# Gated convolution layer followed by three-branch attention over a paged cache

A Trainium2 kernel in raw Bass, and a series of changes to it. Each change is traced through the code, then its result is given.

The kernel gives each engine its own program inside one `nc.Block()` and orders them with explicit semaphores; `Chain` objects add waits between dependent instructions of one engine. The sync engine streams weights into a four-slot ring, the scalar and GpSimd engines split them into high and low parts in `w_hi` and `w_lo`, and the tensor engine multiplies them granule by granule into PSUM and counts `w_used`. The vector and scalar engines do the norms, the convolution, the rotary step, the softmax and the gating, mostly in loops of eight, two or three trips. Most working buffers are slices of one SBUF tensor, `big`, whose columns are reused by successive phases. Most constants arrive, with the page table and `w_cmp`, by 13 DMAs counted on `consts_in`, after which the vector engine prepares `own`, `w2` and `tri`.

## The inputs

The reference program's inputs, by name, type and shape:

~~~text
x_prompt: float32 [1, 256, 2048]
x_sample: float32 [8, 8, 2048]
state_conv: float32 [1, 8, 2, 2048]
cache_kv: float32 [160, 128, 4, 4, 128]
state_win: float32 [8, 512, 2, 4, 128]
page_table: int32 [8, 16]
g_a: float32 [1, 2048]
w_in_a: float32 [1, 2048, 8192]
conv_w: float32 [1, 3, 2048]
w_out_a: float32 [1, 2048, 2048]
g_kv: float32 [2048]
w_kv: float32 [2048, 3072]
g_k: float32 [3, 128]
w_cmp: float32 [64, 2, 4]
g_b: float32 [1, 2048]
w_qz: float32 [1, 2048, 8240]
g_q: float32 [1, 128]
w_out_b: float32 [1, 2048, 2048]
~~~

## The kernel

This version passes the check below. Parts that the changes do not touch are left out, as marked.

~~~python
from contextlib import ExitStack
import numpy as np
import concourse.bass as bass
import concourse.mybir as mybir
F32 = mybir.dt.float32
FR = mybir.dt.float32r
BF16 = mybir.dt.bfloat16
I32 = mybir.dt.int32
ACT = mybir.ActivationFunctionType
ALU = mybir.AluOpType
AX = mybir.AxisListType
P = 128
D = 2048
KT = D // P
NP = 256
B, T = 8, 8
NS = B * T
NT = NP + NS
H, G = 16, 4
HD = 128
PAST, PAGE, BLK, WIN = 2048, 128, 64, 512
N_SEL = 16
NPG = PAST // PAGE
NBK = PAST // BLK
PBK = NP // BLK
MID = NBK - 2
KEEP = N_SEL - 3
EPS = 1e-6
NEG = -1e30
SCALE = HD ** -0.5
UNIT = 256
GATES = 3 * H
WS = 4
WSZ = KT // 4 * UNIT
GK = 2
GSZ = GK * UNIT
GPS = WSZ // GSZ
HS = 4
HALF = KT // 2 // GK
ZS = 2
CS = 2
CPG = 4
TPP = CPG * PAGE // P
GROUPS = NPG // CPG
VS = 5
VSZ = 2 * G * HD
TOK = ((0, P), (P, P), (NP, NS))
class Chain:
    def __init__(self, eng, sem):
        self.eng, self.sem, self.base, self.n = eng, sem, 0, 0
    def __call__(self, ins):
        self.n += 1
        ins.then_inc(self.sem, 1)
        self.eng.wait_ge(self.sem, self.base + self.n)
    def enter(self, i, per):
        self.start, self.per = self.base + self.n, per
        self.base, self.n = i * per + self.start, 0
    def leave(self, trips):
        assert self.n == self.per, (self.n, self.per)
        self.base, self.n = self.start + trips * self.per, 0
T_USES = ([("keys", c, g) for c in range(2) for g in range(G)] + [("probs_win", 0, 0)]
# ... lines 62 to 64 left out
NTU = len(T_USES)
assert NTU % 2 == 0
CHUNKS = 1 + PAST // 512
NSU = CHUNKS + 4
NMU = 11
KEY_USE = (0, 2, 4, 8, 10)
VWIN_USE, VSEL_USE, V_USES = 6, 12, 20
def build(nc, ins, consts, outs, scratch):
# ... lines 73 to 76 left out
    with ExitStack() as ctx:
        def sem(name):
            return ctx.enter_context(nc.semaphore(name))
        ps = ctx.enter_context(nc.psum_tensor("ps", [P, 8, 512], F32))
        def sb(name, *shape, dt=F32):
            return ctx.enter_context(nc.sbuf_tensor(name, [P, *shape], dt))
# ... lines 83 to 95 left out
        WRING = 7168
# ... lines 97 to 100 left out
        BIG = 30480
        big = sb("big", BIG)
        class Region:
            def __init__(self, lo, hi):
                self.at, self.hi = lo, hi
            def take(self, *shape):
                n = int(np.prod(shape))
                v = big[:, self.at:self.at + n]
                self.at += n
                assert self.at <= self.hi, ("region", self.at, self.hi)
                if len(shape) > 1:
                    names = "abcd"[:len(shape)]
                    v = v.rearrange(f"p ({' '.join(names)}) -> p {' '.join(names)}", **dict(zip(names, shape)))
                return v
# ... lines 115 to 118 left out
        VLO = WSZ + 2048
        assert ZS * GSZ <= WSZ and VLO + (VS - 1) * VSZ <= WRING and VLO + VSZ >= WS * WSZ
        vslot = [wring[:, VLO + s * VSZ:VLO + (s + 1) * VSZ].rearrange("p (k c) -> p k c", k=2) for s in range(VS - 1)]
        XLO = BIG - KT * NT
        xT = big[:, XLO:BIG].rearrange("p (k t) -> p k t", k=KT)
        rstd = big[:, XLO - NT:XLO]
        keep = Region(0, BIG)
        qS = keep.take(B, H * T)
        qP = keep.take(H, NP)
        kTs = keep.take(2, G, NT)
        vts = keep.take(2, 3, G * HD)
        pcK = keep.take(G, PBK)
        pcV = keep.take(G, HD)
        tmp = Region(keep.at, XLO - NT)
        kro = tmp.take(G, NT)
        vto, kto = tmp.take(3, 3, G * HD), tmp.take(3, 3, G * HD)
        HEADS = tmp.at
        raw, sq, rs, kn, ra = (tmp.take(2, NT) for _ in range(5))
        wgt = wring[:, WS * WSZ:WS * WSZ + KT * GATES].rearrange("p (k c) -> p k c", c=GATES)
        wg_hi, wg_lo = (w[:].rearrange("p h k c -> p (h k c)")[:, 0:KT * GATES].rearrange("p (k c) -> p k c", c=GATES)
                        for w in (w_hi, w_lo))
        hnf_b = [big[:, a:a + 2 * NT].rearrange("p (k t) -> p k t", t=NT) for a in range(HEADS, HEADS + 8 * NT, 2 * NT)]
        gd = kro[:, 0, :]
        early = Region(0, XLO - NT)
        yT = early.take(KT, NT)
        pgs = early.take(CS, CPG, 2 * G * HD)
        pg = [pgs[:, s] for s in range(CS)]
        xin = big[:, KT * NT:KT * NT + 3 * D].rearrange("p (t d) -> p t d", t=3)
        cpad = early.take(2, NP + 2)
        spad = early.take(2, B, T + 2)
        csb = early.take(2, NT)
        ssum = big[:, early.at:early.at + 4 * NT].rearrange("p (q t) -> p q t", q=4)
        ez, bc = (early.take(2, NT) for _ in range(2))
        stT = early.take(KT, 2 * B)
        cso = early.take(KT, 2 + 2 * B)
        kcs = early.take(HD)
        xsq = early.take(KT, NT)
        small = yT.rearrange("p k t -> p (k t)")
        vecs, stin = small[:, 0:P], small[:, P:P + D]
        trif = small[:, P + D:P + D + MID * MID].rearrange("p (j i) -> p j i", i=MID)
# ... lines 159 to 163 left out
        LATE = main.at
        KTb = main.take(G, 512)
        Pp = KTb.rearrange("p g k -> p (g k)")[:, 0:4 * 384].rearrange("p (a q) -> p a q", a=4)
        S = main.take(WIN + NS + PAST + NS)
        PT = [main.take(4, P) for _ in range(2)]
# ... lines 169 to 176 left out
        qst = main.take(2, NP)
        qSb = main.take(H * T)
        vcst, kcst = main.take(HD), main.take(P)
        msb = main.take(P)
        pcm, psc, bmask = main.take(P), main.take(NBK), main.take(NBK)
        pcT = main.take(H * T)
        pcTp = main.take(2, NP)
        pcs = main.take(4, PBK)
        stat = main.take(64)
        otmp = main.take(2, NP)
        vslot.append(main.take(2, VSZ // 2))
        late = Region(LATE, XLO)
        oTs = late.take(H, NS)
        oadd = late.take(H, NS)
        xst = [late.take(2, NT) for _ in range(2)]
        ysb = [late.take(3, UNIT) for _ in range(2)]
        WN, SL, SN = WIN, WIN + NS, WIN + NS + PAST
        CS_BANKS = (5, 6, 7, 3)
        KT_BANKS, VT_BANKS = (2, 3, 1), (6, 7, 0)
        x_in, misc_in, consts_in = [sem("x_in0"), sem("x_in1")], sem("misc_in"), sem("consts_in")
        w2_zero, w2_done, consts_used = sem("w2_zero"), sem("w2_done"), sem("consts_used")
        tp_full, tpd_free, tpa_free = sem("tp_full"), sem("tpd_free"), sem("tpa_free")
        vec_full, vec_out = sem("vec_full"), sem("vec_out")
        sq_out, sum_out, sum_full, var_out, sd_out, hn_out = (sem(n) for n in (
            "sq_out", "sum_out", "sum_full", "var_out", "sd_out", "hn_out"))
        w_full, w_used = [sem(f"w_full{s}") for s in range(WS)], sem("w_used")
        wait_carrier = sem("wait_carrier")
        hi_out, split_out, hn_raw, hn_hid = sem("hi_out"), sem("split_out"), sem("hn_raw"), sem("hn_hid")
        z_full = [sem(f"z_full{s}") for s in range(ZS)]
        v_full, v_used = [sem(f"v_full{s}") for s in range(VS)], sem("v_used")
        pg_full, pg_used = [sem(f"pg_full{s}") for s in range(CS)], sem("pg_used")
        c_out, h_used, e_out, zc_used, b_used, y_out = (sem(n) for n in (
            "c_out", "h_used", "e_out", "zc_used", "b_used", "y_out"))
        kc_out, vc_out = sem("kc_out"), sem("vc_out")
        kct_full, kct_out = sem("kct_full"), sem("kct_out")
        cs_full, cs_out = sem("cs_full"), sem("cs_out")
        x1_out = sem("x1_out")
        dchain, achain = sem("dchain"), sem("achain")
        cs_store, x1_store, kv_store, wcopy = (sem(n) for n in ("cs_store", "x1_store", "kv_store", "wcopy"))
        sqr_out, hs_full, hv_out, hsd_out, rope_out, kcp_out = (sem(n) for n in (
            "sqr_out", "hs_full", "hv_out", "hsd_out", "rope_out", "kcp_out"))
        kt_full, kt_out, vt_out = sem("kt_full"), sem("kt_out"), sem("vt_out")
        pc_full, pc_out, pv_full, pv_out, vts_out = (sem(n) for n in ("pc_full", "pc_out", "pv_full", "pv_out", "vts_out"))
        wg_in, wg_out, g_full, ge_out, gd_out, gates_out = (sem(n) for n in ("wg_in", "wg_out", "g_full", "ge_out", "gd_out", "gates_out"))
        gb_full, gb_used = sem("gb_full"), sem("gb_used")
        st_sample, st_prompt = sem("st_sample"), sem("st_prompt")
        t_full, t_free = sem("t_full"), sem("t_free")
        s_full, s_free, m_full, m_free = sem("s_full"), sem("s_free"), sem("m_full"), sem("m_free")
        ze_out, zu_free = sem("ze_out"), sem("zu_free")
        cexp_in, cexp_out, wexp_in, wexp_out, sexp_in, sexp_out, pexp_in, pexp_out = (sem(n) for n in (
            "cexp_in", "cexp_out", "wexp_in", "wexp_out", "sexp_in", "sexp_out", "pexp_in", "pexp_out"))
        p_ready, rank_out, pp_ready, os_full = sem("p_ready"), sem("rank_out"), sem("pp_ready"), sem("os_full")
        x1_back = sem("x1_back")
        ots_out, xst_out, y_full, y_free = sem("ots_out"), sem("xst_out"), sem("y_full"), sem("y_free")
        y_stored = [sem("y_stored0"), sem("y_stored1")]
        U_MIX, U_KV, U_QUERY, U_OUT = 64, 80, 104, 120
        G_Z = U_OUT * HALF
        ZG = 3 * KT // GK
        G_OUT = G_Z + B * ZG
        HDALL = H * HD
        def wload(sp, w, half, col, use, n):
            col = sp.snap(col)
            for q in range(2):
                s, row = (2 * n + q) % WS, (2 * half + q) * D // 4
                sp.wait_ge(split_out, use * HALF + GPS * (q + 1))
                sp.sem_inc(wait_carrier, 1)
                sp.dma_start(slot[s], w[row:row + D // 4, bass.ds(col, UNIT)]
                             .rearrange("(k p) c -> p k c", p=P)).then_inc(w_full[s], 16)
        def empty_t(eng, copy, n, i):
            kind, c, g = T_USES[n]
            bank = 4 + n % 2
            if kind == "keys":
                eng.wait_ge(*((s_full, i * NSU + c) if c else (m_full, i * NMU + 1)))
            eng.wait_ge(t_full, i * NTU + n + 1)
            four = ps[:, bank, :].rearrange("p (a q) -> p a q", a=4)
# ... lines 252 to 262 left out
        NORM_A, MIXED, NORM_KV, NORM_B, GATED = range(1, 6)
        RAWS = (NORM_A, NORM_KV, NORM_B)
        PIECES = KT // GK
        piece = lambda q: slice(GK * q, GK * q + GK)
        def normed(buf):
            return lambda q: [((slice(None), piece(q)), buf[q % len(buf)])]
        def mixed(q):
            return [((slice(None), piece(q)), yT[:, piece(q)])]
        def gated(q):
            return [((slice(None), piece(q), slice(0, NP)), qP[:, piece(q)]),
                    ((slice(None), piece(q), slice(NP, NT)), oTs[:, piece(q)])]
        SMAX, SSUM = 52, 56
        N_CONSTS = 13
        block = ctx.enter_context(nc.Block())
        @block.sync
        def _(sp):
            sp.dma_start(ident[:], consts["ident"]).then_inc(x_in[0], 16)
            for half in range(2):
                cols = slice(half * D // 2, (half + 1) * D // 2)
                for tt, (t0, n) in enumerate(TOK[:2]):
                    sp.dma_start(xin[:, tt, cols], x_prompt[0, t0:t0 + n, cols]).then_inc(x_in[half], 16)
                sp.dma_start(xin[0:NS, 2, cols], x_sample.rearrange("b t d -> (b t) d")[:, cols]).then_inc(x_in[half], 16)
            sp.dma_start(ones[:], consts["ones"]).then_inc(x_in[1], 16)
            sp.dma_start(vecs[0:16, :], g_a.rearrange("l (k p) -> (l k) p", p=P)).then_inc(misc_in, 16)
            sp.dma_start(vecs[16:32, :], g_kv.rearrange("(k p) -> k p", p=P)).then_inc(misc_in, 16)
            sp.dma_start(vecs[32:48, :], g_b.rearrange("l (k p) -> (l k) p", p=P)).then_inc(misc_in, 16)
            sp.dma_start(vecs[48:96, :], conv_w.rearrange("l w (k p) -> (l w k) p", p=P)).then_inc(misc_in, 16)
            sp.dma_start(vecs[96:99, :], g_k).then_inc(misc_in, 16)
            sp.dma_start(vecs[99:100, :], g_q).then_inc(misc_in, 16)
            sp.dma_start(stin[0:2 * B, :], state_conv.rearrange("l b w d -> (l b w) d")).then_inc(misc_in, 16)
            for half in range(2):
                wload(sp, w_in_a[0], half, D, half, half)
            for t, name in ((group, "group"), (causal, "causal"), (cosT, "cosT"), (sinT, "sinT"),
                            (newmask, "newmask"), (winmask, "winmask"), (trif, "tri"), (pcmask, "pcmask"), (pckeep, "pckeep"),
                            (csb[:, 1, 0:P // (BLK // TPP)], "inblk")):
                sp.dma_start(t if name in ("tri", "inblk") else t[:], consts[name]).then_inc(consts_in, 16)
            sp.dma_start(ptab[0:1, :], page_table.rearrange("(o b) n -> o (b n)", o=1)).then_inc(consts_in, 16)
            for lo in (0, BLK):
                sp.dma_start(csb[lo:lo + BLK, 0, 0:2 * G], w_cmp.rearrange("l c g -> l (c g)")).then_inc(consts_in, 16)
            sp.wait_ge(consts_in, 16 * N_CONSTS)
            def conv_step(i, first):
                for n in range(8):
                    quarter, half = (1, 2, 3, 0)[n // 2], n % 2
                    if not (first and n < 2):
                        wload(sp, w_in_a[0], half, i * UNIT + quarter * D, i * 8 + n, n)
                    if first and n == 0:
                        sp.wait_ge(tp_full, KT)
                    if n % 2 == 0:
                        q = n // 2
                        for k in range(CPG):
                            page = sp.value_load(ptab[0:1, bass.ds(i * NPG + q * CPG + k, 1)], min_val=0, max_val=cache_kv.shape[0] - 1)
                            if k == 0:
                                sp.wait_ge(pg_used, i * GROUPS + q + 1)
                            sp.dma_start(pg[q % CS][:, k, :], cache_kv[bass.ds(page, 1), :, 0:2].rearrange(
# ... lines 317 to 323 left out
            def window_copy(b):
                sp.dma_start(win_s[bass.ds(b, 1), 0:WIN - T].rearrange("o l c g d -> o (l c g d)"),
                             state_win[bass.ds(b, 1), T:WIN].rearrange("o l c g d -> o (l c g d)")).then_inc(wcopy, 16)
# ... lines 327 to 336 left out
            def zload(i, use):
                u, kk, s = use // 8, use % 8, use % ZS
                col = sp.snap(i * UNIT + (1 + u) * HDALL)
                sp.wait_ge(split_out, i * ZG + (G_Z + WS * GPS - ZS + use + 1))
                sp.dma_start(zslot[s], w_qz[0, kk * GK * P:(kk + 1) * GK * P, bass.ds(col, UNIT)]
                             .rearrange("(k p) c -> p k c", p=P)).then_inc(z_full[s], 16)
# ... lines 343 to 363 left out
            def gload(i, u):
                row = sp.snap(i * 2 + u * H)
                if u or not isinstance(i, int):
                    sp.wait_ge(gb_used, i * 3 + u)
                sp.dma_start(gbc, gates_dram[bass.ds(row, 2), :].rearrange("(o h) t -> o h t", o=1)
                             .to_broadcast([P, 2, NT])).then_inc(gb_full, 16)
            def main_step(i, first):
                for c in range(CHUNKS):
# ... lines 372 to 417 left out
        def _(pool):
# ... lines 419 to 433 left out
            def rest_of(g, raw, h):
                pool.wait_ge(hi_out, g + 1)
                nc.gpsimd.tensor_tensor(w_lo[:, h], raw, as_f32(w_hi[:, h]), ALU.subtract).then_inc(split_out, 1)
            def split(g, raw, h):
                pool.wait_ge(w_used, g + 1)
                pool.sem_inc(wait_carrier, 1)
                nc.gpsimd.tensor_scalar(w_hi[:, h], raw, 1.0, 0.0, ALU.mult, ALU.add).then_inc(hi_out, 1)
                rest_of(g, raw, h)
            def rests(lo, hi):
                with pool.Fori(lo * HALF // (WS * GPS), hi * HALF // (WS * GPS)) as j:
                    for g in range(WS * GPS):
                        rest_of(j * (WS * GPS) + g, slot[g // GPS][:, g % GPS * GK:(g % GPS + 1) * GK, :], g % HS)
# ... lines 446 to 449 left out
            def zsplit(i, n):
                pool.wait_ge(z_full[n % ZS], i * (16 * ZG // ZS) + 16 * (n // ZS + 1))
                split(i * ZG + (G_Z + n), zslot[n % ZS], n % HS)
            def stage_sample(i):
                nc.gpsimd.tensor_copy(vcst, vcN[:, bass.ds(i, 1)].rearrange("p o d -> p (o d)")).then_inc(st_sample, 1)
                nc.gpsimd.tensor_copy(kcst, kcT[:, bass.ds(i, 1)].rearrange("p o n -> p (o n)")).then_inc(st_sample, 1)
                nc.gpsimd.tensor_copy(qSb, qS[:, bass.ds(i, 1), :].rearrange("p o c -> p (o c)")).then_inc(st_sample, 1)
# ... lines 457 to 471 left out
            for n in range(HS):
                zsplit(0, n)
            pool.wait_ge(rope_out, 15)
            pool.wait_ge(vts_out, 2)
            pool.wait_ge(pv_out, 1)
# ... lines 477 to 494 left out
        def _(pe):
            def mm(out, lhsT, rhs, start=True, stop=True, **kw):
                return nc.tensor.matmul(out, lhsT, rhs, start=start, stop=stop, **kw)
            def tr(out, in_):
                n = in_.shape[0]
                return nc.tensor.transpose(out, in_, ident[0:n, 0:n])
# ... lines 501 to 515 left out
            def sum_partitions(n, bank):
                for q in range(4):
                    pe.wait_ge(sum_out, 4 * (n - 1) + q + 1)
                    last = mm(ps[:, bank, 0:NT], ones[:], ssum[:, q, :], start=q == 0, stop=q == 3)
                last.then_inc(sum_full, 1)
            sum_partitions(1, 4)
            def products(out, w, x, start, stop):
                (wh, wl), (xh, xl) = w, x
                mm(out, wh, xh, start=start, stop=False, skip_group_check=True)
                mm(out, wh, xl, start=False, stop=False, skip_group_check=True)
                return mm(out, wl, xh, start=False, stop=stop, skip_group_check=True)
            def granule(g, k, c):
                return w_hi[:, g % HS, k, c], w_lo[:, g % HS, k, c]
            def split_wait(g):
                pe.wait_ge(split_out, g + (WS * GPS + 1))
# ... lines 531 to 590 left out
            def head_sums(q):
                pe.wait_ge(sqr_out, 2 + q + 1)
                mm(ps[:, 4, 0:NT], ones[:], sq[:, 0, :])
                mm(ps[:, 5, 0:NT], ones[:], sq[:, 1, :]).then_inc(hs_full, 1)
# ... lines 595 to 656 left out
            with pe.Fori(0, B) as i:
                t_at = [0]
                def t_bank(known_free=False):
                    n = t_at[0]
                    t_at[0] += 1
                    if not known_free:
                        pe.wait_ge(t_free, i * NTU + n + 1)
                    return 4 + n % 2
                def t_emptied(kind, c, g):
                    pe.wait_ge(t_free, i * NTU + T_USES.index((kind, c, g)) + 3)
                def m_bank(n):
                    pe.wait_ge(m_free, i * NMU + n)
# ... lines 669 to 690 left out
                def scores(c):
                    pe.wait_ge(s_free, i * NSU + c + 1)
                    for g in range(G):
                        t_emptied("keys", c, g)
                        last = mm(ps[32 * g:32 * g + 32, 6, :], qSb[:, 32 * g:32 * g + 32], KTb[:, g, :])
                        if g == 0:
                            last.then_inc(v_used, 1)
                    last.then_inc(s_full, 1)
# ... lines 699 to 710 left out
                def pv_new(br):
                    for g in range(G):
                        last = mm(ps[32 * g:32 * g + 32, 7, 0:HD], PTn[0:NS, br, 32 * g:32 * g + 32],
                                  vts[0:NS, br, 2, g * HD:(g + 1) * HD], start=False, stop=True, skip_group_check=True)
                    last.then_inc(m_full, 1)
                def prompt_scores(qt, t):
                    pe.wait_ge(s_free, i * NSU + CHUNKS + qt * 2 + t + 1)
                    nk = (qt + 1) * P
                    for br in range(2):
                        last = mm(ps[:, 6, br * 256:br * 256 + nk], qst[:, t, qt * P:(qt + 1) * P],
                                  kTs[:, br, bass.ds(i // 2, 1), 0:nk].rearrange("p o k -> p (o k)"))
                    last.then_inc(s_full, 1)
# ... lines 723 to 778 left out
                for c in range(5):
                    if c < 4:
                        pe.wait_ge(sexp_out, i * 5 + (c + 1 if c < 3 else 5))
                    bank = t_bank(c == 4)
                    if c < 4:
# ... lines 784 to 856 left out
        def _(dve):
# ... lines 858 to 867 left out
            def rest(q, n, src):
                dve.wait_ge(hn_hid, PIECES * (n - 1) + q + 1)
                for d, x in src(q):
                    ins = v.tensor_tensor(hn_lo[d], x, as_f32(hn_hi[d]), ALU.subtract)
                ins.then_inc(hn_out, 1)
# ... lines 873 to 882 left out
                                                     scalar=vecT[:, gcol + kt:gcol + kt + 1], in1=rstd, op0=ALU.mult, op1=ALU.mult)
                    ins.then_inc(hn_raw, 1)
            def sum_squares(n, q):
                dve.wait_ge(sq_out, 4 * (n - 1) + q + 1)
                v.tensor_reduce(ssum[:, bass.ds(q, 1), :].rearrange("p o t -> p (o t)"),
                                xsq[:, bass.ds(q * 4, 4), :].rearrange("p k t -> p t k"), AX.X, ALU.add).then_inc(sum_out, 1)
            def norm(n, bank, gcol, filling):
                dve.wait_ge(sum_full, n)
                v.tensor_scalar(rstd, ps[:, bank, 0:NT], 1.0 / D, EPS, ALU.mult, ALU.add).then_inc(var_out, 1)
                dve.wait_ge(sd_out, n)
                link(v.reciprocal(rstd, rstd))
                scale_rows(filling, gcol, hnf)
            for q in range(4):
                sum_squares(1, q)
            dve.wait_ge(vec_out, 2)
            norm(1, 4, 0, NORM_A)
            dve.wait_ge(consts_in, 16 * N_CONSTS)
            dve.wait_ge(w2_zero, 1)
            pair = csb[:, 1, 0:2 * G].rearrange("p (g n) -> p g n", n=2)
            link(v.tensor_tensor(csb[:, 1, 2 * G:3 * G], pair[:, :, 0], pair[:, :, 1], ALU.add))
            link(v.tensor_scalar(own[:].rearrange("p (g n) -> p g n", n=NBK), csb[:, 1, 2 * G:3 * G].unsqueeze(2).to_broadcast([P, G, NBK]),
                                 -NEG, NEG, ALU.mult, ALU.add))
            for n, lo in enumerate((0, BLK)):
                v.tensor_copy(w2[lo:lo + BLK, :, :, n].rearrange("p c g -> p (c g)"), csb[lo:lo + BLK, 0, 0:2 * G]).then_inc(w2_done, 1)
            v.tensor_copy(tri[:], trif).then_inc(consts_used, 1)
            with dve.Fori(0, B) as i:
                link.enter(i, 6)
                done = lambda u: dve.wait_ge(w_used, (i * 8 + (1 + 2 * u + 2)) * HALF)
                done(1)
                dve.wait_ge(c_out, i + 1)
                v.tensor_tensor(cpad[:, :, 2:], csb[:, :, 0:NP], ps[:, 2:4, 0:NP], ALU.mult)
                for t in range(2):
                    ins = v.tensor_tensor(spad[:, t, :, 2:], csb[:, t, NP:NT].rearrange("p (b s) -> p b s", b=B),
                                          ps[:, 2 + t, NP:NT].rearrange("p (b s) -> p b s", b=B), ALU.mult)
                ins.then_inc(h_used, 1)
                for t in range(2):
                    ins = v.tensor_copy(spad[:, t, :, 0:2], stT[:, bass.ds(i * 2 + t, 1), :].rearrange("p o (b w) -> p (o b) w", w=2))
                link(ins)
                v.tensor_copy(cso[:, bass.ds(i * 2, 2), 0:2], cpad[:, :, NP:NP + 2])
                for t in range(2):
                    v.tensor_copy(cso[:, bass.ds(i * 2 + t, 1), 2:].rearrange("p o (b w) -> p (o b) w", w=2), spad[:, t, :, T:T + 2])
                for w in range(3):
# ... lines 925 to 945 left out
                dve.wait_ge(zc_used, i + 1 + 1)
                v.tensor_tensor(yT[:, bass.ds(i * 2, 2), :], bc, ez, ALU.mult).then_inc(y_out, 1)
                dve.wait_ge(kct_full, i + 1)
                v.tensor_copy(kcT[:, bass.ds(i, 1)].rearrange("p o n -> p (o n)"), ps[:, 5, 0:P]).then_inc(kct_out, 1)
# ... lines 950 to 952 left out
            with dve.Fori(0, 2) as i:
                for u in range(4):
                    dve.wait_ge(w_used, (i * 8 + (1 + U_MIX + 2 * u + 2)) * HALF)
                    x = xT[:, bass.ds(i * 8 + 2 * u, 2), :]
                    v.tensor_tensor(x, x, ps[:, 2 * (u % 2):2 * (u % 2) + 2, 0:NT], ALU.add).then_inc(x1_out, 1)
                    if u % 2 == 1:
                        sum_squares(2, i * 2 + u // 2)
            norm(2, 4, KT, NORM_KV)
            def head_norm(q, gain, outs_, before):
                dve.wait_ge(hs_full, q + 1)
                v.tensor_scalar(rs, ps[:, 4:6, 0:NT], 1.0 / HD, EPS, ALU.mult, ALU.add).then_inc(hv_out, 1)
                dve.wait_ge(hsd_out, q + 1)
                link(v.reciprocal(rs, rs))
                link(v.scalar_tensor_tensor(out=kn, in0=raw, scalar=gain, in1=rs, op0=ALU.mult, op1=ALU.mult))
# ... lines 967 to 973 left out
                o, sel = outs_[-1]
                v.tensor_tensor(o, sel(ra), sel(sq), ALU.add).then_inc(rope_out, 1)
            with dve.Fori(0, 3) as i:
                link.enter(i, 6)
                for gp in range(2):
                    def before(gp=gp):
                        if gp == 0:
                            dve.wait_ge(kcp_out, i + 1)
                            dve.wait_ge(kt_full, i * 3 + 1)
                    head_norm(i * 2 + gp, vecT[:, bass.ds(i + 96, 1)], [(kro[:, 2 * gp:2 * gp + 2, :], lambda a: a)], before)
                dve.wait_ge(w_used, (i * 8 + (1 + U_KV + 8)) * HALF)
                for tt in (2, 0, 1):
                    nt = TOK[tt][1]
                    v.tensor_copy(vto[0:nt, bass.ds(i, 1), tt, :].rearrange("p o c -> p (o c)"), ps[0:nt, VT_BANKS[tt], :]).then_inc(vt_out, 1)
            link.leave(3)
            dve.wait_ge(rope_out, 7)
            scale_rows(NORM_B, 2 * KT, hnf_b)
            dve.wait_ge(pc_full, 1)
            v.tensor_copy(pcK.rearrange("p g n -> p (g n)"), ps[:, 6, 0:G * PBK]).then_inc(pc_out, 1)
            v.tensor_copy(pcvT[:].rearrange("p g n -> p (g n)"), ps[:, 7, 0:G * PBK]).then_inc(pc_out, 1)
            dve.wait_ge(ge_out, 1)
            v.tensor_scalar(gd[0:GATES], gd[0:GATES], 1.0, None, ALU.add).then_inc(gd_out, 1)
            with dve.Fori(0, 2) as i:
                link.enter(i, 12)
# ... lines 998 to 1011 left out
            PER_MAIN = 28
            with dve.Fori(0, B) as i:
                link.enter(i, PER_MAIN)
                st = lambda a, n=1: stat[:, a:a + n]
                def m_copy(n, out, in_):
                    dve.wait_ge(m_full, i * NMU + n + 1)
                    v.tensor_copy(out, in_).then_inc(m_free, 1)
                    dve.wait_ge(m_free, i * NMU + n + 1)
                def negmax(a, src):
                    link(v.tensor_reduce(st(a), src, AX.X, ALU.max, negate=True))
                    return v.tensor_scalar(st(a), st(a), SCALE, None, ALU.mult)
                def normalise(a, probs):
                    link(v.reciprocal(st(a + 2), st(a + 1)))
                    return v.tensor_scalar(probs, probs, st(a + 2), None, ALU.mult)
                def output(n, br, total):
                    link(v.reciprocal(total, total))
                    dve.wait_ge(m_full, i * NMU + n + 1)
                    v.tensor_scalar(oS[:, br, bass.ds(i, 1), :].rearrange("p o c -> p (o c)"), ps[:, 7, 0:HD], total, None, ALU.mult).then_inc(m_free, 1)
                def z_unit(u):
                    dve.wait_ge(ze_out, i * 3 + u + 1)
                    dve.wait_ge(gb_full, i * 48 + 16 * (u + 1))
                    v.scalar_tensor_tensor(out=ezm, in0=ezm, scalar=1.0, in1=gbc, op0=ALU.add, op1=ALU.mult).then_inc(gb_used, 1)
                    dve.wait_ge(gb_used, i * 3 + u + 1)
                    link(v.reciprocal(ezm, ezm))
                    bank = 2 * (u % 2)
                    v.tensor_tensor(zgP[:, u], ezm[:, :, 0:NP], ps[:, bank:bank + 2, 0:NP], ALU.mult)
                    v.tensor_tensor(zS[:, u, bass.ds(i * 2, 2), :], ezm[:, :, NP:NT], ps[:, bank:bank + 2, NP:NT], ALU.mult).then_inc(zu_free, 1)
                def s_wait(n):
                    dve.wait_ge(s_full, i * NSU + n + 1)
                def sel_scores(c):
                    s_wait(c)
                    lo = 8 * (c - 1)
                    v.tensor_tensor(S[:, SL + lo * BLK:SL + (lo + 8) * BLK].rearrange("p (n l) -> p n l", l=BLK),
                                    ps[:, 6, :].rearrange("p (n l) -> p n l", l=BLK),
                                    bmask[:, lo:lo + 8].unsqueeze(2).to_broadcast([P, 8, BLK]), ALU.add).then_inc(s_free, 1)
                    dve.wait_ge(s_free, i * NSU + c + 2)
                    end = lo * BLK + 8 * BLK + (NS if c == 4 else 0)
                    link(v.tensor_reduce(st(SMAX + c - 1), S[:, SL + lo * BLK:SL + end], AX.X, ALU.max))
# ... lines 1050 to 1052 left out
                v.tensor_tensor(S[:, WN:WN + NS], ps[:, 7, P:P + NS], nm, ALU.add)
                v.tensor_tensor(S[:, SN:SN + NS], ps[:, 7, P + NS:P + 2 * NS], nm, ALU.add).then_inc(m_free, 1)
                dve.wait_ge(m_free, i * NMU + 1 + 1)
                negmax(0, msb).then_inc(cexp_in, 1)
# ... lines 1057 to 1074 left out
                link(v.tensor_reduce(bmask[:, 1:1 + MID], gt, AX.X, ALU.add))
                v.tensor_scalar(bmask[:, 1:1 + MID], bmask[:, 1:1 + MID], float(KEEP), NEG, ALU.is_ge, ALU.mult).then_inc(rank_out, 1)
                dve.wait_ge(rank_out, i + 1)
                sel_scores(1)
# ... lines 1079 to 1087 left out
                def prompt_scores(qt, t):
                    s_wait(CHUNKS + 2 * qt + t)
                    bank = ps[:, 6, :].rearrange("p (a k) -> p a k", a=2)
                    if qt:
                        v.tensor_copy(Sp[:, qt, 2 * t:2 * t + 2, 0:P], bank[:, :, 0:P])
                    v.tensor_tensor(Sp[:, qt, 2 * t:2 * t + 2, qt * P:(qt + 1) * P], bank[:, :, qt * P:(qt + 1) * P],
                                    causal[:].unsqueeze(1).to_broadcast([P, 2, P]), ALU.add).then_inc(s_free, 1)
                def prompt_max(qt):
                    dve.wait_ge(s_free, i * NSU + CHUNKS + 2 * qt + 3)
                    link(v.tensor_reduce(st(16 + 4 * qt, 4), Sp[:, qt, :, 0:(qt + 1) * P], AX.X, ALU.max, negate=True))
                    v.tensor_scalar(st(16 + 4 * qt, 4), st(16 + 4 * qt, 4), SCALE, None, ALU.mult).then_inc(pexp_in, 1)
                def prompt_scale(qt):
                    dve.wait_ge(pexp_out, i * 3 + qt + 1)
                    link(v.reciprocal(st(32 + 4 * qt, 4), st(24 + 4 * qt, 4)))
                    a = Sp[:, qt, :, 0:(qt + 1) * P]
                    v.tensor_tensor(a, a, st(32 + 4 * qt, 4).unsqueeze(2).to_broadcast([P, 4, (qt + 1) * P]), ALU.mult).then_inc(pp_ready, 1)
                dve.wait_ge(m_full, i * NMU + 7 + 1)
                four = lambda a: a.unsqueeze(2).to_broadcast([P, 4, PBK])
                mask = lambda a: a[:].unsqueeze(2).to_broadcast([P, 2, 2, PBK])
                pcs4 = pcs.rearrange("p (q t) n -> p q t n", t=2)
                v.tensor_tensor(pcs4, ps[:, 7, 0:4 * PBK].rearrange("p (q t n) -> p q t n", q=2, t=2), mask(pcmask), ALU.add).then_inc(m_free, 1)
                dve.wait_ge(m_free, i * NMU + 7 + 1)
                prompt_scores(0, 0)
# ... lines 1111 to 1122 left out
                link(v.tensor_tensor(pcs, pcs, four(st(48, 4)), ALU.mult))
                v.tensor_tensor(pcs4, pcs4, mask(pckeep), ALU.mult).then_inc(pp_ready, 1)
                z_unit(2)
                dve.wait_ge(sexp_out, i * 5 + 5)
# ... lines 1127 to 1129 left out
                for n, br in ((9, 1), (10, 2), (11, 0)):
                    dve.wait_ge(m_full, i * NMU + n + 1)
                    pso = ps[:, 6 if n == 10 else 7, :].rearrange("p (t q) -> p t q", t=2)
                    v.tensor_tensor(o if n == 9 else otmp, zgP[:, br], pso, ALU.mult).then_inc(m_free, 1)
                    dve.wait_ge(m_free, i * NMU + n + 1)
                    if n > 9:
# ... lines 1136 to 1138 left out
            def gate(q):
                heads, cols = slice(4 * q, 4 * q + 4), slice(4 * q * T, (4 * q + 4) * T)
                for br in range(3):
# ... lines 1142 to 1147 left out
                    if br == 1:
                        link(v.tensor_tensor(oTs[:, heads], oTs[:, heads], oadd[:, heads], ALU.add))
                v.tensor_tensor(oTs[:, heads], oTs[:, heads], oadd[:, heads], ALU.add).then_inc(ots_out, 1)
                dve.wait_ge(ots_out, q + 1)
            gate(0)
# ... lines 1153 to 1157 left out
        def _(act):
            s = nc.scalar
            link = Chain(act, achain)
            for kt in range(1, KT, 2):
                act.wait_ge(tp_full, kt + 1)
                s.copy(xT[:, kt, :], ps[:, kt % 8, 0:NT]).then_inc(tpa_free, 1)
            def lead_w(i, before, lo, hi):
                for g in range(lo, hi):
                    if g % GPS == 0:
                        act.wait_ge(w_full[g // GPS % WS], i * (16 * 32 // (WS * GPS)) + 16 * ((before + g) // (WS * GPS) + 1))
                    act.wait_ge(w_used, i * 32 + (before + g + 1))
                    s.copy(w_hi[:, g % HS], slot[g // GPS % WS][:, g % GPS * GK:(g % GPS + 1) * GK, :]).then_inc(hi_out, 1)
            def lead(n, src, ready=None, beside=lambda q: None):
                for q in range(PIECES):
                    if ready:
                        act.wait_ge(*ready(q))
                    for d, x in src(q):
                        ins = s.copy(hn_hi[d], x)
                    ins.then_inc(hn_hid, 1)
                    beside(q)
            def raws(n):
                return lambda q: (hn_raw, PIECES * RAWS.index(n) + q + 1)
            def square(q):
                s.activation(xsq[:, bass.ds(q * 4, 4), :], xT[:, bass.ds(q * 4, 4), :], ACT.Square).then_inc(sq_out, 1)
            def norm(n):
                act.wait_ge(var_out, n)
                s.activation(rstd, rstd, ACT.Sqrt).then_inc(sd_out, 1)
# ... lines 1185 to 1191 left out
            with act.Fori(0, B) as i:
                lead_w(i, 0, HS, 12)
                act.wait_ge(w_used, (i * 8 + (1 + 2)) * HALF)
                act.wait_ge(w2_done, 2)
                act.wait_ge(h_used, i + 1)
                s.copy(csb, ps[:, 0:2, 0:NT]).then_inc(c_out, 1)
                lead_w(i, 0, 12, 28)
                act.wait_ge(w_used, (i * 8 + (1 + 6)) * HALF)
# ... lines 1200 to 1224 left out
            def squares(q, use, bank):
                act.wait_ge(w_used, use * HALF)
                act.wait_ge(rope_out, q + 1)
                s.copy(raw, ps[:, bank:bank + 2, 0:NT])
                s.activation(sq, ps[:, bank:bank + 2, 0:NT], ACT.Square).then_inc(sqr_out, 1)
            def root(q):
                act.wait_ge(hv_out, q + 1)
                s.activation(rs, rs, ACT.Sqrt).then_inc(hsd_out, 1)
            for i in range(3):
                lead_w(i, at, HS if i else PIECES + 2, 12)
# ... lines 1235 to 1242 left out
                for tt, (t0, nt) in enumerate(TOK):
                    act.wait_ge(kt_full, i * 3 + tt + 1 + 1)
                    s.copy(kto[0:nt, bass.ds(i, 1), tt, :].rearrange("p o c -> p (o c)"), ps[0:nt, KT_BANKS[tt], :]).then_inc(kt_out, 1)
                if i < 2:
                    lead_w(i, at, 32, 32 + HS)
                act.wait_ge(cs_store, 32)
                s.copy(kTs[:, bass.ds(i // 2, 1)].rearrange("p o g t -> p (o g) t"), kro).then_inc(kcp_out, 1)
            act.wait_ge(wg_in, 16)
            act.wait_ge(w_used, HS + U_QUERY * HALF)
# ... lines 1252 to 1282 left out
            act.wait_ge(kv_store, 16 * 12)
            act.wait_ge(rope_out, 15)
            act.wait_ge(gates_out, 16)
            act.wait_ge(x1_store, 16)
            act.wait_ge(vts_out, 2)
            with act.Fori(0, B) as i:
                st = lambda a, n=1: stat[:, a:a + n]
                def empty(lo, hi):
                    for n in range(lo, hi):
                        if T_USES[n][0] == "probs_win":
                            act.wait_ge(rank_out, i + 1)
                        empty_t(act, s.copy, n, i)
                def exp_z(u):
                    act.wait_ge(w_used, i * ZG + (HS + G_Z + 8 * u + 8))
                    act.wait_ge(zu_free, i * 3 + u + 1)
                    s.activation(ezm, ps[:, 2 * (u % 2):2 * (u % 2) + 2, 0:NT], ACT.Exp, scale=-1.0).then_inc(ze_out, 1)
                def exp_prompt(qt, lo=0, hi=4):
                    act.wait_ge(pexp_in, i * 3 + qt + 1)
                    for a in range(lo, hi):
                        x = Sp[:, qt, a, 0:(qt + 1) * P]
                        ins = s.activation(x, x, ACT.Exp, bias=st(16 + 4 * qt + a), scale=SCALE, accum_out=st(24 + 4 * qt + a))
                    if hi == 4:
                        ins.then_inc(pexp_out, 1)
# ... lines 1306 to 1345 left out
_INS = ['x_prompt', 'x_sample', 'state_conv', 'cache_kv', 'state_win', 'page_table', 'g_a', 'w_in_a', 'conv_w', 'w_out_a',
        'g_kv', 'w_kv', 'g_k', 'w_cmp', 'g_b', 'w_qz', 'g_q', 'w_out_b']
_OUTS = [(1, NP, D), (B, T, D), (1, 1, 2, D), (1, B, 2, D), (1, NP, 4, G, HD), (B, T, 4, G, HD), (1, NP, 2, G, HD),
         (B, WIN, 2, G, HD)]
def tables():
    f = np.float32
    half = HD // 2
    inv = (10000.0 ** (-np.arange(half) / half)).astype(f)
    pos = np.concatenate([np.arange(NP), np.tile(PAST + np.arange(T), B)]).astype(f)
    ang = (pos[None, :] * inv[:, None]).astype(np.float64)
    row, t = np.arange(P), np.arange(P) % T
    new_b, new_t = np.arange(NS) // T, np.arange(NS) % T
    ok_new = (new_b[None, None] == np.arange(B)[None, :, None]) & (new_t[None, None] <= t[:, None, None])
    blk_end = np.arange(PBK) * BLK + BLK - 1
    ok_cmp = blk_end[None, None] <= row[:, None, None] + P * np.arange(2)[None, :, None]
    hide = lambda ok: np.where(ok, 0.0, NEG).astype(f)
    j = np.arange(MID)
    return {
        "ident": np.eye(P, dtype=f),
        "ones": np.ones((P, P), f),
        "inblk": (row[:, None] // (BLK // TPP) == np.arange(P // (BLK // TPP))[None]).astype(f),
        "group": ((row[:, None] // 32 == row[None] // 32) & (t[:, None] == t[None])).astype(f),
        "causal": hide(row[None] <= row[:, None]),
        "cosT": np.tile(np.cos(ang), (2, 1)).astype(f),
        "sinT": np.concatenate([np.sin(ang), -np.sin(ang)]).astype(f),
        "newmask": hide(ok_new),
        "winmask": hide(np.arange(T)[None] > t[:, None]),
        "tri": np.tile((j[None] < j[:, None]).astype(f)[None], (P, 1, 1)),
        "pcmask": hide(ok_cmp),
        "pckeep": ok_cmp.astype(f),
    }
def kernel(**inputs):
    import concourse.bacc as bacc
    from concourse.bass_utils import run_bass_kernel_spmd
    nc = bacc.Bacc("TRN2", target_bir_lowering=False, num_devices=1, dynamic_dma_scratch_size=1024)
    arrays, ins = {}, []
    for name in _INS:
        a = np.ascontiguousarray(inputs[name])
        arrays[f"in_{name}"] = a
        ins.append(nc.dram_tensor(f"in_{name}", a.shape, mybir.dt.from_np(a.dtype), kind="ExternalInput").ap())
    consts = {}
    for name, a in tables().items():
        arrays[f"table_{name}"] = a
        consts[name] = nc.dram_tensor(f"table_{name}", a.shape, F32, kind="ExternalInput").ap()
    outs = [nc.dram_tensor(f"out_{n}", shape, F32, kind="ExternalOutput").ap() for n, shape in enumerate(_OUTS)]
    scratch = [nc.dram_tensor("gates", (GATES, NT), F32, kind="Internal").ap(),
               nc.dram_tensor("x1", (P, KT * NT), F32, kind="Internal").ap()]
# ... lines 1393 to 1396 left out
~~~

## The check

Each version is built for the chip and then run in the instruction-level simulator with its race detector on. The run must end, and the outputs must be finite and agree with the reference within bounds. A version can fail by a data race (a PSUM bank conflict among them), a semaphore race, a deadlock, NaN or inf, wrong values, a read of memory that it has not written, or a refusal by the build. The simulator fills memory that was never written with NaN and refuses most reads of bytes that still belong to an earlier tile.

## Change 1, to the kernel above

~~~diff
--- before.py
+++ after.py
@@ -40,7 +40,6 @@
 ZS = 2
 CS = 2
 CPG = 4
-TPP = CPG * PAGE // P
 GROUPS = NPG // CPG
 VS = 5
 VSZ = 2 * G * HD
@@ -294,8 +293,8 @@
                 wload(sp, w_in_a[0], half, D, half, half)
             for t, name in ((group, "group"), (causal, "causal"), (cosT, "cosT"), (sinT, "sinT"),
                             (newmask, "newmask"), (winmask, "winmask"), (trif, "tri"), (pcmask, "pcmask"), (pckeep, "pckeep"),
-                            (csb[:, 1, 0:P // (BLK // TPP)], "inblk")):
-                sp.dma_start(t if name in ("tri", "inblk") else t[:], consts[name]).then_inc(consts_in, 16)
+                            (own, "own")):
+                sp.dma_start(t[:] if t is not trif else t, consts[name]).then_inc(consts_in, 16)
             sp.dma_start(ptab[0:1, :], page_table.rearrange("(o b) n -> o (b n)", o=1)).then_inc(consts_in, 16)
             for lo in (0, BLK):
                 sp.dma_start(csb[lo:lo + BLK, 0, 0:2 * G], w_cmp.rearrange("l c g -> l (c g)")).then_inc(consts_in, 16)
@@ -898,10 +897,6 @@
             norm(1, 4, 0, NORM_A)
             dve.wait_ge(consts_in, 16 * N_CONSTS)
             dve.wait_ge(w2_zero, 1)
-            pair = csb[:, 1, 0:2 * G].rearrange("p (g n) -> p g n", n=2)
-            link(v.tensor_tensor(csb[:, 1, 2 * G:3 * G], pair[:, :, 0], pair[:, :, 1], ALU.add))
-            link(v.tensor_scalar(own[:].rearrange("p (g n) -> p g n", n=NBK), csb[:, 1, 2 * G:3 * G].unsqueeze(2).to_broadcast([P, G, NBK]),
-                                 -NEG, NEG, ALU.mult, ALU.add))
             for n, lo in enumerate((0, BLK)):
                 v.tensor_copy(w2[lo:lo + BLK, :, :, n].rearrange("p c g -> p (c g)"), csb[lo:lo + BLK, 0, 0:2 * G]).then_inc(w2_done, 1)
             v.tensor_copy(tri[:], trif).then_inc(consts_used, 1)
@@ -1363,7 +1358,7 @@
     return {
         "ident": np.eye(P, dtype=f),
         "ones": np.ones((P, P), f),
-        "inblk": (row[:, None] // (BLK // TPP) == np.arange(P // (BLK // TPP))[None]).astype(f),
+        "own": hide(row[:, None] // 32 == row[None] // NBK),
         "group": ((row[:, None] // 32 == row[None] // 32) & (t[:, None] == t[None])).astype(f),
         "causal": hide(row[None] <= row[:, None]),
         "cosT": np.tile(np.cos(ang), (2, 1)).astype(f),
~~~

The change loads `own` by DMA from a new host table instead of computing it on the vector engine from `inblk`, and removes the constant `TPP`. Two things are to be checked: whether the table holds, in `own`'s layout, the values the removed instructions produced and arrives before any reader, and whether no remaining line uses `TPP`.

The removed path started from `inblk`: with `TPP` 4, `BLK // TPP` is 16, so it held eight indicator columns of `row // 16`. Adding the column pairs gave 1 in column g where `row // 32` is g. `-NEG, NEG, ALU.mult, ALU.add` turned 1 into 0 and 0 into -1e30, repeated over `NBK` = 32 columns for each g. The new table is 0 where `row[:, None] // 32 == row[None] // NBK` and `NEG` elsewhere, 128 by 128 with g outermost: the same values.

The list keeps ten entries. With `ptab` and two `w_cmp` loads that is 13 DMAs of 16, so `dve.wait_ge(consts_in, 16 * N_CONSTS)` passes at 208, with every load landed. That wait stood in front of the removed instructions, so whatever was ordered behind them is ordered behind the load. `link` derives its later counts from `self.n`, so two fewer calls keep waits and increments matched.

The printed lines name `TPP` in its definition, the `csb` slice and the `inblk` table. The diff deletes all three, leaving no printed use undefined.

Verdict: it passes the check.

Result: the version passed the check.

## Change 2, on top of change 1

~~~diff
--- before.py
+++ after.py
@@ -40,6 +40,7 @@
 ZS = 2
 CS = 2
 CPG = 4
+TPP = CPG * PAGE // P
 GROUPS = NPG // CPG
 VS = 5
 VSZ = 2 * G * HD
@@ -897,6 +898,10 @@
             norm(1, 4, 0, NORM_A)
             dve.wait_ge(consts_in, 16 * N_CONSTS)
             dve.wait_ge(w2_zero, 1)
+            pair = csb[:, 1, 0:2 * G].rearrange("p (g n) -> p g n", n=2)
+            link(v.tensor_tensor(csb[:, 1, 2 * G:3 * G], pair[:, :, 0], pair[:, :, 1], ALU.add))
+            link(v.tensor_scalar(own[:].rearrange("p (g n) -> p g n", n=NBK), csb[:, 1, 2 * G:3 * G].unsqueeze(2).to_broadcast([P, G, NBK]),
+                                 -NEG, NEG, ALU.mult, ALU.add))
             for n, lo in enumerate((0, BLK)):
                 v.tensor_copy(w2[lo:lo + BLK, :, :, n].rearrange("p c g -> p (c g)"), csb[lo:lo + BLK, 0, 0:2 * G]).then_inc(w2_done, 1)
             v.tensor_copy(tri[:], trif).then_inc(consts_used, 1)
~~~

The change restores `TPP` and the two vector instructions that compute `own` from `csb[:, 1, 0:2 * G]`, while `own` is still loaded from its table. Two things are to be checked: whether the DMA into `own` has landed before the `tensor_scalar` overwrites it, and whether `csb[:, 1, 0:2 * G]` holds the block indicators when the `tensor_tensor` reads it.

The load of `own` is one of 13 DMAs that each add 16 to `consts_in`. The vector engine passes `dve.wait_ge(consts_in, 16 * N_CONSTS)` at 208, ahead of both restored instructions. The Trainium skill's DMA page says that the full increment means the data has landed, so the `tensor_scalar` overwrites a finished load.

In `big`, `yT`, `pgs`, `cpad` and `spad` take 5120, 8192, 516 and 160 columns, so `csb` covers 13988 to 14628 and `csb[:, 1, 0:2 * G]` is 14308 to 14316. The tenth list entry fills `own`; the `w_cmp` loads write only the first eight columns of plane 0 of `csb`. `xin` ends at 11264, `vecs`, `stin` and `trif` lie inside `yT`, and `ssum` begins at 14628.

`s.copy(csb, ps[:, 0:2, 0:NT])` fills both planes, but it waits for `w2_done` 2, raised by copies that stand behind the `tensor_tensor`. The `tensor_tensor` therefore reads eight columns of `big` that hold only the simulator's fill. The mask in `own` would be computed from them.

Verdict: it reads memory that it has not written, or goes out of bounds.

Result: the version read memory that it had not written, or went out of bounds.

~~~text
RuntimeError: Attempt to read data for sbuf tensor big (id: 29) accessed memory that's uninitialized
~~~

## Change 3, to the kernel above

~~~diff
--- before.py
+++ after.py
@@ -898,12 +898,12 @@
             norm(1, 4, 0, NORM_A)
             dve.wait_ge(consts_in, 16 * N_CONSTS)
             dve.wait_ge(w2_zero, 1)
+            for n, lo in enumerate((0, BLK)):
+                v.tensor_copy(w2[lo:lo + BLK, :, :, n].rearrange("p c g -> p (c g)"), csb[lo:lo + BLK, 0, 0:2 * G]).then_inc(w2_done, 1)
             pair = csb[:, 1, 0:2 * G].rearrange("p (g n) -> p g n", n=2)
             link(v.tensor_tensor(csb[:, 1, 2 * G:3 * G], pair[:, :, 0], pair[:, :, 1], ALU.add))
-            link(v.tensor_scalar(own[:].rearrange("p (g n) -> p g n", n=NBK), csb[:, 1, 2 * G:3 * G].unsqueeze(2).to_broadcast([P, G, NBK]),
-                                 -NEG, NEG, ALU.mult, ALU.add))
-            for n, lo in enumerate((0, BLK)):
-                v.tensor_copy(w2[lo:lo + BLK, :, :, n].rearrange("p c g -> p (c g)"), csb[lo:lo + BLK, 0, 0:2 * G]).then_inc(w2_done, 1)
+            v.tensor_scalar(own[:].rearrange("p (g n) -> p g n", n=NBK), csb[:, 1, 2 * G:3 * G].unsqueeze(2).to_broadcast([P, G, NBK]),
+                            -NEG, NEG, ALU.mult, ALU.add)
             v.tensor_copy(tri[:], trif).then_inc(consts_used, 1)
             with dve.Fori(0, B) as i:
                 link.enter(i, 6)
~~~

The change moves the two instructions that compute `own` behind the `w2` copies that raise `w2_done`, and drops `link` from the second. Two things are to be checked: whether every reader of `own` is ordered after the `tensor_scalar` without that `link`, and whether the scalar engine's first copy into `csb` is ordered after both instructions have read `csb[:, 1]`.

Behind the `tensor_scalar` on the vector engine stand the `tri` copy and, in trip 0 of the loop, `link(ins)`. The Trainium skill's PSUM page calls the VectorE queue strict FIFO, so the wait in that `link`, on a later instruction's completion, also covers the `tensor_scalar`. A reader of `own` beyond that point on this engine finds it written.

The scalar engine's `s.copy(csb, ps[:, 0:2, 0:NT])` overwrites both planes of `csb`. In trip 0 it waits for `w_used` 12, which counts tensor-engine granules, for `w2_done` 2 and for `h_used` 1. The vector loop raises `h_used` only after `dve.wait_ge(c_out, i + 1)`, and this very copy raises `c_out`, so the first `h_used` count cannot come from that loop.

Among the printed waits, that leaves `w2_done` to order the copy behind the constant setup. Its two increments now come from copies issued before the `tensor_tensor`, so they say nothing of its read of `csb[:, 1, 0:2 * G]`. The scalar engine may overwrite those columns during that read: a data race. The `tensor_scalar` read of `csb[:, 1, 2 * G:3 * G]` is equally exposed, one instruction later.

Verdict: it fails with a data race.

Result: the version failed with a data race.

~~~text
RaceCondition: Single-core race (core 0)
WRITE(big) without proper synchronization with prior op READ(big) which is DVE instruction #44, but this WRITE is only synchronized with DVE instructions through #43.
Prior Instruction I-8261 : DVE TensorTensor out=[dt.float32@big_set+14316:[[30480, 128], [1, 4]]] in=[dt.float32@big_set+14308:[[30480, 128], [2, 4]], dt.float32@big_set+14309:[[30480, 128], [2, 4]]] op=AluOpType.add  update:S[dchain]++1
Current Instruction I-9494 : ACT TensorCopy wait:S[h_used]>=R[Activation_tmp_9491] out=[dt.float32@big_set+13988:[[30480, 128], [1, 640]]] in=[dt.float32@ps_set:[[4096, 128], [512, 2], [1, 320]]]  update:S[c_out]++1
~~~
